# A change to a kernel

A Trainium2 kernel in Tile. Each change is traced through the code before it is run; then its result is given, and at the end why.

## The inputs

From the reference program:

~~~python
D_MODEL = 1024
BATCH = 1
SEQ = 128
DEPTH = 2
DEC_BATCH = 1
DEC_SEQ = 512
PAST_LEN = 128
GRID_W = 64
ATTN_BLOCK = 128
WINDOW = 128
SGU_CHUNK = 128
RET_CHUNK = 128
HEAD_DIM = 64
GROUP_WIDTH = D_MODEL // 4
A_HEADS = GROUP_WIDTH // HEAD_DIM
A_KV_HEADS = A_HEADS // 2
A_GROUP = A_HEADS // A_KV_HEADS
B_HEADS = 4
B_HEAD_DIM = GROUP_WIDTH // B_HEADS
C_HEADS = 4
C_HEAD_DIM = GROUP_WIDTH // C_HEADS
D_GROUPS = 4
D_GROUP_DIM = GROUP_WIDTH // D_GROUPS
POOL_WINDOWS = (2, 4, 8, 16)
D_FF = 2816
CONV_W = 3
ROPE_BASE = 10000.0
LN_EPS = 1e-5
NEG_INF = -1e30
SPLIT_SIZES = (GROUP_WIDTH, A_KV_HEADS * HEAD_DIM, A_KV_HEADS * HEAD_DIM,
               GROUP_WIDTH, GROUP_WIDTH,
               GROUP_WIDTH, GROUP_WIDTH, GROUP_WIDTH, GROUP_WIDTH, GROUP_WIDTH,
               GROUP_WIDTH)
IN_WIDTH = sum(SPLIT_SIZES)
kernel_name = "hybrid_prefix_diffusion_step"
F32 = jnp.float32
_first_inputs = setup_inputs
_narrow_inputs = setup_inputs
~~~

The reference program's inputs, by name, type and shape:

~~~text
x_prompt: float32 [1, 128, 1024]
x_sample: float32 [1, 512, 1024]
cache_attn_k: float32 [1, 2, 128, 2, 64]
cache_attn_v: float32 [1, 2, 128, 2, 64]
state_ret: float32 [1, 2, 2, 4, 64, 64]
c: float32 [1, 1024]
c_ctx: float32 [1024]
w_ada: float32 [2, 1024, 6144]
b_ada: float32 [2, 6144]
w_in: float32 [2, 1024, 2560]
w_out: float32 [2, 1024, 1024]
attn_sink: float32 [2, 4]
sgu_norm_w: float32 [2, 256]
sgu_norm_b: float32 [2, 256]
sgu_ws: float32 [2, 4, 128, 128]
sgu_bs: float32 [2, 4, 128]
ret_decay: float32 [2, 2, 4]
ret_gn_w: float32 [2, 2, 256]
pool_w: float32 [2, 4, 64, 64]
pool_scale: float32 [2, 256]
ffn_up: float32 [2, 1024, 5632]
ffn_conv_w: float32 [2, 3, 5632]
ffn_conv_b: float32 [2, 5632]
ffn_down: float32 [2, 2816, 1024]
ln_w: float32 [2, 2, 1024]
ln_b: float32 [2, 2, 1024]
~~~

## The kernel

This version passes the check below. Parts that the changes do not touch are left out, as marked.

~~~python
import math
from contextlib import ExitStack
import concourse.bass as bass
import concourse.tile as tile
from concourse import mybir
from concourse._compat import with_exitstack
F32 = mybir.dt.float32
F32R = mybir.dt.float32r
AF = mybir.ActivationFunctionType
ALU = mybir.AluOpType
AX = mybir.AxisListType
P = 128
D = 1024
KD = D // P
DEPTH = 2
NLAT = 512
DFF = 2816
KF = DFF // P
HD = 64
EPS = 1e-5
ALPHA = (2.0 * DEPTH) ** 0.25
SPLITS = (256, 128, 128, 256, 256, 256, 256, 256, 256, 256, 256)
OFFS = [sum(SPLITS[:i]) for i in range(len(SPLITS))]
O_QA, O_KA, O_VA, O_UB, O_VB, O_QC, O_KC, O_VC, O_GF, O_GB, O_PD = OFFS
POOL_WINDOWS = (2, 4, 8, 16)
W = 642
NT = 5
SPLIT_COL = 386
UW = 664
C_ID, C_BD, C_MASK, C_RELF, C_TRIF, C_RELB, C_TRIB = 0, 128, 256, 768, 896, 1024, 1152
C_IQ, C_KC, C_COS, C_SIN, C_PF = 1280, 1536, 1538, 2050, 2562
C_N = 2594
def tcol(t):
    return 0 if t == 0 else 130 + (t - 1) * P
def cond_of(t):
    return 0 if t == 0 else 1
def make_consts():
# ... lines 38 to 57 left out
    for p in range(P):
# ... lines 59 to 63 left out
        c[p, C_SIN:C_SIN + NLAT] = -s if (d % half) < 16 else s
    for g, win in enumerate(POOL_WINDOWS):
        n = P
        tt = np.arange(n)
        cnt = np.minimum(tt + win // 2, n) - np.maximum(tt - win // 2, 0)
        fac = (f32(win) / cnt.astype(f32)).astype(f32)
        rows = slice((g % 2) * HD, (g % 2) * HD + HD)
        b = C_PF + (g // 2) * 16
# ... lines 72 to 75 left out
def kernel_body(
    ctx, tc, x_prompt, x_sample, cache_k, cache_v, state_ret, c_lat, c_ctx,
    w_ada, b_ada, w_in, w_out, attn_sink, sgu_nw, sgu_nb, sgu_ws, sgu_bs, ret_decay, ret_gn_w,
    pool_w, pool_scale, ffn_up, ffn_conv_w, ffn_conv_b, ffn_down, ln_w, ln_b, consts,
    y_prompt, y_sample, new_k, new_v, new_s,
):
    nc = tc.nc
    V, S, G, T = nc.vector, nc.scalar, nc.gpsimd, nc.tensor
    load, side = nc.sync.dma_start, nc.gpsimd.dma_start
    NW, NU = 12, 23
    one = ctx.enter_context(tc.tile_pool(name="one", bufs=1))
    par = ctx.enter_context(tc.tile_pool(name="par", bufs=2))
    stg = ctx.enter_context(tc.tile_pool(name="stg", bufs=3))
    wp = ctx.enter_context(tc.tile_pool(name="wp", bufs=NW))
    up = ctx.enter_context(tc.tile_pool(name="up", bufs=NU))
    sm = ctx.enter_context(tc.tile_pool(name="sm", bufs=8))
    pp = ctx.enter_context(tc.tile_pool(name="pp", bufs=8, space=bass.MemoryType.PSUM))
    drm = ctx.enter_context(tc.tile_pool(name="drm", bufs=2, space=bass.MemoryType.DRAM))
    cnt = [0]
    def nm(p):
        cnt[0] += 1
        return f"{p}{cnt[0]}"
    def unit(shape, name="u"):
        u = up.tile([P, UW], F32, tag="u", name=nm(name))[:, 0:math.prod(shape[1:])]
        if len(shape) == 3:
            u = u.rearrange("p (a b) -> p a b", b=shape[2])
        elif len(shape) == 4:
            u = u.rearrange("p (a b c) -> p a b c", b=shape[2], c=shape[3])
        return u
    def small(n, name="s"):
        return sm.tile([P, n], F32, tag=f"s{n}", name=nm(name))
    def bank(n=512, name="m"):
        return pp.tile([P, 512], F32, tag="m", name=nm(name))[:, 0:n]
    ident = one.tile([P, P], F32, name="ident")
    bd = one.tile([P, P], F32, name="bd")
    epsb = one.tile([P, 1], F32, name="epsb")
    mhalf = one.tile([P, 4], F32, name="mhalf")
    zero = one.tile([P, 2 * KD], F32, name="zero")
    hh = one.tile([P, KD, W], F32R, name="hh")
    hl = one.tile([P, KD, W], F32R, name="hl")
    y8 = one.tile([P, KD, W], F32, name="y8")
    cs = one.tile([P, KD, 2], F32, name="cs")
    scT = one.tile([P, KD, 32], F32, name="scT")
# ... lines 119 to 125 left out
    class Cols:
        n = 2
        def __init__(self, src, c0, regroup=False):
            self.src, self.c0, self.regroup = src, c0, regroup
        def dma(self):
            self.st = stg.tile([P, KD, 256], F32, tag="st", name=nm("st"))
            load(out=self.st, in_=self.src[:, self.c0:self.c0 + 256].rearrange("(k p) c -> p k c", p=P))
        def view(self, u):
            if self.regroup:
                v = self.st.rearrange("p k (kv g d) -> p k kv g d", kv=2, g=2)[:, :, :, u, :]
                return v, (KD, P), lambda w: w.rearrange("p k (kv d) -> p k kv d", kv=2)
            return self.st[:, :, u * P:(u + 1) * P], (KD, P), None
    class Vals(Cols):
        def view(self, u):
            return self.st[:, 4 * u:4 * u + 4, :], (4, 256), None
    class Rows:
        def __init__(self, chunks):
            self.chunks, self.n = chunks, len(chunks) // 2
        def dma(self):
            self.st = stg.tile([P, 4, 512], F32, tag="st", name=nm("st"))
            for j, pieces in enumerate(self.chunks):
                for p0, p1, ap in pieces:
                    load(out=self.st[p0:p1, j, :], in_=ap)
        def view(self, u):
            return self.st[:, 2 * u:2 * u + 2, :], (2, 512), None
    class Later:
        n = 0
        def __init__(self, dma):
            self.dma = dma
    class AdaStage:
        n = 0
        def __init__(self, l, b, k):
            self.l, self.b, self.k = l, b, k
        def dma(self):
            self.st = stg.tile([P, 4, 512], F32, tag="st", name=nm("st"))
            wv = w_ada[self.l].rearrange("(p k) (j n) -> k p j n", k=KD, n=512)
            load(out=self.st, in_=wv[self.k][:, 4 * self.b:4 * self.b + 4, :])
    def split(view, shape, sub, eng):
        wh = wp.tile([P] + list(shape), F32R, tag="w", name=nm("wh"))
        wl = wp.tile([P] + list(shape), F32R, tag="w", name=nm("wl"))
        oh, of, ol = wh, wh.bitcast(F32), wl
        if sub is not None:
            oh, of, ol = sub(oh), sub(of), sub(ol)
        S.activation(out=oh, in_=view, func=AF.Copy)
        eng.tensor_tensor(out=ol, in0=view, in1=of, op=ALU.subtract)
        return wh, wl
    class Stream:
        NB = 3
        def __init__(self):
            self.stages, self.i_dma, self.i_split, self.u_split = [], 0, 0, 0
            self.ready, self.live = [], 0
            self.pool_share = self.clock = self.count = 0
        def add(self, *st):
            self.stages += st
        def start(self):
            while self.i_dma < min(self.NB, len(self.stages)):
                self._dma()
        def _dma(self):
            if self.i_dma < len(self.stages):
                st = self.stages[self.i_dma]
                st.dma()
                st.born = self.clock
                self.i_dma += 1
        def advance(self, limit=99, age=2):
            self.clock += 1
            while self.i_split < self.i_dma and limit > 0:
                st = self.stages[self.i_split]
                if isinstance(st, Later):
                    self.i_split += 1
                    self._dma()
                    continue
                if isinstance(st, AdaStage):
                    if self.clock - st.born < age:
                        break
                    ada_step(st)
                    self.i_split += 1
                    self._dma()
                    limit -= 1
                    continue
                if self.live >= NW // 2:
                    break
                self.count += 1
                eng = G if self.pool_share and self.count % self.pool_share == 0 else V
                self.ready.append(split(*st.view(self.u_split), eng))
                self.live += 1
                limit -= 1
                self.u_split += 1
                if self.u_split == st.n:
                    self.i_split += 1
                    self.u_split = 0
                    self._dma()
        def take(self):
            while not self.ready:
                self.advance(1, 0)
            return self.ready.pop(0)
        def free(self, n=1, limit=99):
            self.live -= n
            self.advance(limit)
    ws = Stream()
    class Ada:
        pass
    adas = {}
    def ada_new(l):
        a = Ada()
        a.modT = par.tile([P, 4, KD, 2], F32, tag="modT", name=nm("modT"))
        a.scratch = drm.tile([2, 2, D], F32, tag="gs", name=nm("gs"))
        adas[l] = a
    def ada_step(st):
        l, b, k = st.l, st.b, st.k
        if l not in adas:
            ada_new(l)
        a = adas[l]
        if k == 0:
            a.row = unit([P, 512], name="row")
            G.memset(a.row, 0.0)
            src = b_ada[l, 2048 * b:2048 * (b + 1)].rearrange("(j n) -> j n", n=512)
            for j in range(4):
                side(out=a.row[32 * j:32 * j + 2, :], in_=src[j].partition_broadcast(2))
            a.ps = bank(name="ada")
        for j in range(4):
            T.matmul(a.ps[32 * j:32 * j + 32, :], scT[:, k, :], st.st[:, j, :],
                     start=(k == 0), stop=(k == KD - 1), tile_position=(0, 32 * j))
        if k == KD - 1:
            V.tensor_tensor(out=a.row, in0=a.ps, in1=a.row, op=ALU.add)
            pending.append([2, lambda: ada_finish(a, b)])
    pending = []
    def flush(now=False):
        for p in list(pending):
            p[0] -= 1
            if now or p[0] <= 0:
                pending.remove(p)
                p[1]()
    def ada_finish(a, b):
        for gate, j0 in {0: [], 1: [(0, 0)], 2: [(1, 2)]}[b]:
            for jj in range(2):
                j = j0 + jj
                side(out=a.scratch[gate, :, jj * 512:(jj + 1) * 512], in_=a.row[32 * j:32 * j + 2, :])
        pt = bank(name="adaT")
        ptv = pt.rearrange("p (q j c) -> p q j c", q=4, j=4)
        for q in range(4):
            T.transpose(pt[:, q * P:(q + 1) * P], a.row[:, q * P:(q + 1) * P], ident)
        for j0, s in {0: [(0, 0), (2, 1)], 1: [(2, 2)], 2: [(0, 3)]}[b]:
            for jj in range(2):
                V.tensor_copy(out=a.modT[:, s, 4 * jj:4 * jj + 4, :], in_=ptv[:, :, j0 + jj, 0:2])
    def gate_tiles(a, gate, h):
        out = []
        for cnd in range(2):
            g = unit([P, 512], name="gate")
            side(out=g, in_=a.scratch[gate, cnd, h * 512:(h + 1) * 512].partition_broadcast(P))
            out.append(g)
        return out
    def params(l):
        rows = unit([P, P], name="prow")
        side(out=rows[0:16, :], in_=ln_w[l].rearrange("a (m p) -> (a m) p", p=P))
        side(out=rows[16:32, :], in_=ln_b[l].rearrange("a (m p) -> (a m) p", p=P))
        side(out=rows[32:34, :], in_=pool_scale[l].rearrange("(m p) -> m p", p=P))
        side(out=rows[34:38, :], in_=ret_gn_w[l].rearrange("a (m p) -> (a m) p", p=P))
        cr = unit([P, 2, P], name="crow")
        side(out=cr[0:88, 0, :], in_=ffn_conv_w[l, 0:2].rearrange("t (f p) -> (t f) p", p=P))
        side(out=cr[0:44, 1, :], in_=ffn_conv_w[l, 2].rearrange("(f p) -> f p", p=P))
        side(out=cr[44:88, 1, :], in_=ffn_conv_b[l].rearrange("(f p) -> f p", p=P))
        return rows, cr
    def params_tiles():
        return (par.tile([P, 38], F32, tag="prm", name=nm("prm")),
                par.tile([P, 4, 44], F32, tag="cwT", name=nm("cwT")))
    def params2(rc, prm, cwT):
        rows, cr = rc
        pt = bank(name="prT")
        T.transpose(pt[:, 0:38], rows[0:38, :], ident[0:38, 0:38])
        T.transpose(pt[:, 128:216], cr[0:88, 0, :], ident[0:88, 0:88])
        T.transpose(pt[:, 256:344], cr[0:88, 1, :], ident[0:88, 0:88])
        V.tensor_copy(out=prm, in_=pt[:, 0:38])
        V.tensor_copy(out=cwT[:, 0:2, :], in_=pt[:, 128:216].rearrange("p (t f) -> p t f", t=2))
        V.tensor_copy(out=cwT[:, 2:4, :], in_=pt[:, 256:344].rearrange("p (t f) -> p t f", t=2))
    def mods(a, prm_ln, which):
        sh, sc = a.modT[:, 2 * which], a.modT[:, 2 * which + 1]
        s = par.tile([P, KD, 2], F32, tag=f"ms{which}", name=nm("ms"))
        V.tensor_scalar(out=s, in0=sc, scalar1=1.0, scalar2=None, op0=ALU.add)
        if prm_ln is None:
            return s, sh
        w, bb = prm_ln
        bcol = par.tile([P, KD, 2], F32, tag=f"mb{which}", name=nm("mb"))
        V.tensor_tensor(out=bcol, in0=s, in1=bb.unsqueeze(2).to_broadcast([P, KD, 2]), op=ALU.mult)
        V.tensor_tensor(out=bcol, in0=bcol, in1=sh, op=ALU.add)
        V.tensor_tensor(out=s, in0=s, in1=w.unsqueeze(2).to_broadcast([P, KD, 2]), op=ALU.mult)
        return s, bcol
    def rstd_of(var, name="rs"):
        v = small(1, name + "v")
        V.tensor_scalar(out=v, in0=var, scalar1=EPS, scalar2=None, op0=ALU.add)
        r = small(1, name)
        G.tensor_tensor(out=r, in0=v, in1=mhalf[:, 0:1], op=ALU.pow)
        return r
    xs = {}
    res = {}
    stats = {}
    def load_res(src, h, only=None, dma=None):
        for t in range(NT) if only is None else (only,):
            x = unit([P, 512], name="xr")
            (dma or side)(out=x, in_=src(t)[:, h * 512:(h + 1) * 512])
            xs[t, h] = x
    def gated(t, ps, gates):
        tmp = unit([P, 512], name="rt")
        V.tensor_tensor(out=tmp, in0=ps, in1=gates[cond_of(t)], op=ALU.mult)
        return tmp
    def resid(t, h, ps, gates, scaled, tmp=None):
        x = xs[t, h]
        if tmp is None:
            tmp = gated(t, ps, gates)
        if scaled:
            V.tensor_tensor(out=x, in0=x, in1=tmp, op=ALU.add)
        else:
            V.scalar_tensor_tensor(out=x, in0=x, scalar=ALPHA, in1=tmp, op0=ALU.mult, op1=ALU.add)
        if h == 0:
            stats[t] = sm.tile([P, 2, 6], F32, tag="bn", name=nm("bn"))
        V.bn_stats(out=stats[t][:, h, :], in_=x)
    def moments(t):
        mv = small(2, "mv")
        V.bn_aggr(out=mv, in_=stats[t])
        v = small(1, "ve")
        V.tensor_scalar(out=v, in0=mv[:, 1:2], scalar1=EPS, scalar2=None, op0=ALU.add)
        r = small(1, "r")
        G.tensor_tensor(out=r, in0=v, in1=mhalf[:, 0:1], op=ALU.pow)
        return mv, r
    def norm(t):
        mv, r = moments(t)
        neg = small(1, "neg")
        V.tensor_scalar(out=neg, in0=mv[:, 0:1], scalar1=-1.0, scalar2=None, op0=ALU.mult)
        nb = small(1, "nb")
        G.tensor_tensor(out=nb, in0=neg, in1=r, op=ALU.mult)
        rn[t] = (r, nb)
    rn = {}
    def normalize(t):
        r, nb = rn.pop(t)
        for h in range(2):
            S.activation(out=xs[t, h], in_=xs[t, h], func=AF.Identity, scale=r, bias=nb)
    def norm_out(t, lnwb, dst):
        mv, r = moments(t)
        lw, lb = lnwb
        for h in range(2):
            x = xs.pop((t, h))
            V.scalar_tensor_tensor(out=x, in0=x, scalar=mv[:, 0:1], in1=lw[h], op0=ALU.subtract, op1=ALU.mult)
            V.scalar_tensor_tensor(out=x, in0=x, scalar=r, in1=lb[h], op0=ALU.mult, op1=ALU.add)
            load(out=dst(t)[:, h * 512:(h + 1) * 512], in_=x)
    def ln_bcast(l, i):
        out = []
        for src in (ln_w, ln_b):
            hs = []
            for h in range(2):
                u = unit([P, 512], name="lnb")
                side(out=u, in_=src[l, i, h * 512:(h + 1) * 512].partition_broadcast(P))
                hs.append(u)
            out.append(hs)
        return out
    def ln_scale(lnwb):
        for hs in lnwb:
            for u in hs:
                G.tensor_scalar(out=u, in0=u, scalar1=ALPHA, scalar2=None, op0=ALU.mult)
    def affine(t, h, lnwb, dst):
        lw, lb = lnwb
        x = xs.pop((t, h))
        G.tensor_tensor(out=x, in0=x, in1=lw[h], op=ALU.mult)
        G.tensor_tensor(out=x, in0=x, in1=lb[h], op=ALU.add)
        side(out=dst[t][:, h * 512:(h + 1) * 512], in_=x)
    def to_h(t, sb):
        s, b = sb
        c = cond_of(t)
        c0 = tcol(t)
        pts = []
        for half in range(2):
            pt = bank(name="hT")
            for q in range(4):
                T.transpose(pt[:, q * P:(q + 1) * P], xs[t, half][:, q * P:(q + 1) * P], ident)
            pts.append(pt)
        h32 = [unit([P, 4, P], name="h32") for _ in range(2)]
        for half in range(2):
# ... lines 401 to 407 left out
                    S.activation(out=dst, in_=src, func=AF.Identity, scale=s[:, m, c:c + 1], bias=b[:, m, c:c + 1])
            if half == 0:
                S.activation(out=hh[:, 0:4, c0:c0 + P], in_=h32[0], func=AF.Copy)
        V.tensor_tensor(out=hl[:, 0:4, c0:c0 + P], in0=h32[0], in1=hhf[:, 0:4, c0:c0 + P], op=ALU.subtract)
        V.tensor_copy(out=hh[:, 4:8, c0:c0 + P], in_=h32[1])
        V.tensor_tensor(out=hl[:, 4:8, c0:c0 + P], in0=h32[1], in1=hhf[:, 4:8, c0:c0 + P], op=ALU.subtract)
    GA, GB = (0, SPLIT_COL), (SPLIT_COL, W)
    def fm_mms(us, lo, hi):
        pss = [bank(hi - lo, name="fm") for _ in us]
        for k in range(KD):
            for (wh, wl), ps in zip(us, pss):
                T.matmul(ps, wh[:, k, :], hh[:, k, lo:hi], start=(k == 0), stop=False)
                T.matmul(ps, wl[:, k, :], hh[:, k, lo:hi], start=False, stop=False)
                T.matmul(ps, wh[:, k, :], hl[:, k, lo:hi], start=False, stop=(k == KD - 1))
        return pss
    def fm_mm(u, lo, hi):
        return fm_mms([u], lo, hi)[0]
    class Mix:
        pass
    def attn_setup(m, l):
# ... lines 428 to 433 left out
        m.sink = par.tile([P, 4], F32, tag="sink", name=nm("sink"))
# ... lines 435 to 439 left out
    def attn_setup2(m):
        pt = bank(P, name="ckT")
        T.transpose(pt, m.ck, ident)
        V.tensor_copy(out=m.ckT, in_=pt)
    def ret_setup(m, l):
# ... lines 445 to 448 left out
        dec = par.tile([P, 8], F32, tag="dec", name=nm("dec"))
        side(out=dec, in_=ret_decay[l].rearrange("a h -> (a h)").partition_broadcast(P))
        s0s = []
        for d in range(2):
            s0 = sm.tile([P, 2, HD], F32, tag="S", name=nm("S"), bufs=10)
            side(out=s0, in_=state_ret[0, l, d].rearrange("(p a) d e -> (a d) p e", a=2))
            s0s.append(s0)
        yield
        ab = small(8, "ab")
        V.tensor_scalar(out=ab, in0=dec, scalar1=-1.0, scalar2=None, op0=ALU.mult)
        V.tensor_tensor(out=ab, in0=ab, in1=dec, op=ALU.min)
        tt = small(8, "tt")
        S.activation(out=tt, in_=ab, func=AF.Exp)
# ... lines 462 to 474 left out
        lgb = par.tile([P, 8], F32, tag="lgb", name=nm("lgb"))
        V.tensor_scalar(out=lgb, in0=dec, scalar1=0.0, scalar2=None, op0=ALU.min)
        V.tensor_tensor(out=lgb, in0=lgb, in1=acc, op=ALU.subtract)
        lgp = par.tile([P, 4], F32, tag="lgp", name=nm("lgp"))
# ... lines 479 to 481 left out
        m.st = [{}, {}]
# ... lines 483 to 506 left out
        m.cd = par.tile([P, 4], F32, tag="cd", name=nm("cd"))
        S.activation(out=m.cd, in_=lgp, func=AF.Exp, scale=float(P))
        m.kd = par.tile([P, 8], F32, tag="kd", name=nm("kd"))
# ... lines 510 to 528 left out
    def pool_setup(m, l):
        m.pw = par.tile([P, 2, HD], F32, tag="pw", name=nm("pw"))
        side(out=m.pw, in_=pool_w[l].rearrange("(t a) c d -> (a c) t d", a=2))
        m.pf = par.tile([P, 2, 2, 8], F32, tag="pf", name=nm("pf"))
        side(out=m.pf, in_=consts[:, C_PF:C_PF + 32].rearrange("p (t e c) -> p t e c", t=2, e=2))
    SWAP = [(i + 16) % 32 for i in range(32)]
    def rope(m, raw):
        sw = unit([P, NLAT], name="sw")
        V.stream_shuffle(out=sw, in_=raw[:, 130:W], mask=SWAP)
        V.tensor_tensor(out=sw, in0=sw, in1=m.sin, op=ALU.mult)
        G.tensor_tensor(out=raw[:, 130:W], in0=raw[:, 130:W], in1=m.cos, op=ALU.mult)
        V.tensor_tensor(out=raw[:, 130:W], in0=raw[:, 130:W], in1=sw, op=ALU.add)
# ... lines 541 to 554 left out
    def attn_block(m, t):
        c0 = tcol(t)
# ... lines 557 to 565 left out
        for kv in range(2):
            r0 = kv * HD
            for g in range(2):
# ... lines 569 to 572 left out
                while i < nb:
                    kind, bt = blocks[i]
                    w = 2 if kind == "k" and t > 0 and i + 1 < nb and blocks[i + 1] == ("k", bt + 1) else 1
                    rhs = m.ckT[r0:r0 + HD, :] if kind == "c" else m.k[r0:r0 + HD, tcol(bt):tcol(bt) + w * P]
                    T.matmul(ps[:, i * P:(i + w) * P], q, rhs, start=True, stop=True, tile_position=(r0, 0))
                    i += w
                Pt = unit([P, n], name="P")
# ... lines 580 to 582 left out
                else:
                    V.tensor_tensor_reduce(out=Pt, in0=ps, in1=m.mask[:, moff:moff + n], scale=1.0, scalar=-3.0e38,
                                           op0=ALU.add, op1=ALU.max, accum_out=mx[:, h:h + 1])
                Ps.append(Pt)
            if kv == 0:
                yield
# ... lines 589 to 604 left out
        for kv in range(2):
            yield
            for b0 in range(0, nb, 2):
                bs_ = list(range(b0, min(b0 + 2, nb)))
                pt = bank(len(bs_) * 256, name="PT")
                for i, b in enumerate(bs_):
                    for g in range(2):
                        T.transpose(pt[:, (2 * i + g) * P:(2 * i + g + 1) * P],
                                    Ps[kv * 2 + g][:, b * P:(b + 1) * P], ident)
                PT = unit([P, len(bs_) * 256], name="PTs")
# ... lines 615 to 620 left out
        yield
        po = bank(256, name="po")
        for b in range(nb):
            kind, bt = blocks[b]
            for kv in range(2):
                vv = (m.cv if kind == "c" else m.v[:, bt, :])[:, kv * HD:(kv + 1) * HD]
                T.matmul(po[kv * HD:(kv + 1) * HD, :], vv, PTs[kv, b],
                         start=(b == 0), stop=(b == nb - 1), tile_position=(0, kv * HD))
        S.activation(out=y8[:, 0:2, c0:c0 + P], in_=po.rearrange("p (g q) -> p g q", g=2), func=AF.Copy)
    def tm_mm(t, units):
        ps = bank(256, name="tm")
        c0 = tcol(t)
        for k in range(KD):
            wh, wl = units[k // 4]
            T.matmul(ps, hh[:, k, c0:c0 + P], wh[:, k % 4, :], start=(k == 0), stop=False)
            T.matmul(ps, hh[:, k, c0:c0 + P], wl[:, k % 4, :], start=False, stop=False)
            T.matmul(ps, hl[:, k, c0:c0 + P], wh[:, k % 4, :], start=False, stop=(k == KD - 1))
        return ps
    def vb_out(m, t, ps):
        bn = sm.tile([P, 6], F32, tag="bn1", name=nm("bn1"))
        V.bn_stats(out=bn, in_=ps)
# ... lines 642 to 668 left out
    def sgu(m):
        for t0, n in ((0, 1), (1, 4)):
            for p in range(2):
                ps = bank(n * P, name="sg")
                for i in range(n):
                    for a in range(2):
                        h = 2 * p + a
                        T.matmul(ps[a * HD:(a + 1) * HD, i * P:(i + 1) * P], m.vn[t0 + i][:, h * HD:(h + 1) * HD],
                                 m.wsT[:, h, :], start=True, stop=True, tile_position=(0, a * HD))
                c0 = tcol(t0)
                V.tensor_tensor(out=y8[:, 2 + p, c0:c0 + n * P].rearrange("p (n i) -> p n i", n=n),
                                in0=ps.rearrange("p (n i) -> p n i", n=n),
                                in1=m.bs[:, p:p + 1, :].to_broadcast([P, n, P]), op=ALU.add)
    def sgu_gate(p, ps, lo, hi):
        for a, b in ((lo, min(hi, P)), (max(lo, 130), hi)):
            if a < b:
                V.tensor_tensor(out=y8[:, 2 + p, a:b], in0=ps[:, a - lo:b - lo], in1=y8[:, 2 + p, a:b], op=ALU.mult)
    def ret_step(m, d, t, kv):
        s1 = sm.tile([P, 2, HD], F32, tag="S", name=nm("S"), bufs=10)
        for p in range(2):
            V.scalar_tensor_tensor(out=s1[:, p, :], in0=m.st[d][t][:, p, :],
                                   scalar=m.cd[:, d * 2 + p:d * 2 + p + 1],
                                   in1=kv[:, p, :], op0=ALU.mult, op1=ALU.add)
        return s1
    def ret_states(m, l):
        kvp = {}
        prev = None
        def products(t, kt, dirs):
# ... lines 697 to 715 left out
            elif t > 1:
                kk = sm.tile([P, 2, HD], F32, tag="S", name=nm("KV"), bufs=10)
# ... lines 718 to 738 left out
        c0 = tcol(t)
# ... lines 740 to 776 left out
        on = unit([P, 2, 2, P], name="on")
# ... lines 778 to 790 left out
    def pool_in(ps_a, ps_b):
        x = unit([P, 664], name="px")
        for a, b in ((0, 8), (136, 144), (656, 664)):
            G.memset(x[:, a:b], 0.0)
        S.activation(out=x[:, 8:136], in_=ps_a[:, 0:P], func=AF.Copy)
        S.activation(out=x[:, 144:400], in_=ps_a[:, 130:386], func=AF.Copy)
        S.activation(out=x[:, 400:656], in_=ps_b, func=AF.Copy)
        return x
    def pool_mix(m, prm, pt, x):
        n = 664
        lo, hi = 1, n
        s = unit([P, n], name="p2")
        G.tensor_tensor(out=s[:, 1:n], in0=x[:, 0:n - 1], in1=x[:, 1:n], op=ALU.add)
        levels = {2: s}
        for w, sh in ((4, 1), (8, 2), (16, 4)):
            if w > POOL_WINDOWS[2 * pt + 1]:
                break
            lo, hi = lo + sh, hi - sh
            s2 = unit([P, n], name=f"p{w}")
            prev = levels[w // 2]
            G.tensor_tensor(out=s2[:, lo:hi], in0=prev[:, lo - sh:hi - sh], in1=prev[:, lo + sh:hi + sh], op=ALU.add)
            levels[w] = s2
        y = unit([P, n], name="py")
# ... lines 814 to 824 left out
        yield
        while m.scored < NT:
            yield
        for c, k, yo in ((8, P, 0), (144, NLAT, 130)):
            ps = bank(k, name="pp")
            for a in range(2):
                r = slice(a * HD, (a + 1) * HD)
                T.matmul(ps[r, :], m.pw[r, pt, :], y[r, c:c + k], start=True, stop=True,
                         tile_position=(a * HD, a * HD))
            S.activation(out=y8[:, 6 + pt, yo:yo + k], in_=ps, func=AF.Copy, scale=prm[:, 32 + pt:33 + pt])
    lanes, late = [], []
    def lane(*gens):
        lanes.append(list(gens))
    def tick():
        flush()
        if late:
            late.pop(0)()
        for ln in list(lanes):
            while ln:
                try:
                    next(ln[0])
                    break
                except StopIteration:
                    ln.pop(0)
                    if ln:
                        continue
                    break
            if not ln:
                lanes.remove(ln)
    def mixers(l, m, prm):
# ... lines 855 to 857 left out
        raws = [y8[:, 0, :], y8[:, 1, :], unit([P, W], name="k"), unit([P, W], name="v")]
        us = [ws.take(), ws.take()]
        pss = fm_mms(us, *GA)
        for i in range(4):
            if i > 1:
                us.append(ws.take())
                pss.append(fm_mm(us[i], *GA))
            S.activation(out=raws[i][:, 0:SPLIT_COL], in_=pss[i], func=AF.Copy)
            yield "start"
            ws.advance()
        attn_setup2(m)
        lane(ret_setup(m, l))
        for i in range(4):
            ps = fm_mm(us[i], *GB)
            S.activation(out=raws[i][:, SPLIT_COL:W], in_=ps, func=AF.Copy)
            if i < 3:
# ... lines 874 to 877 left out
        def keep(o):
            u = ws.take()
            ps = fm_mm(u, *GA)
            S.activation(out=o[:, 0:SPLIT_COL], in_=ps, func=AF.Copy)
            tick()
            ps = fm_mm(u, *GB)
            V.tensor_copy(out=o[:, SPLIT_COL:W], in_=ps)
            ws.free()
            tick()
            return o
        def vals(fn):
            u2 = [ws.take(), ws.take()]
            for t in range(NT):
                fn(m, t, tm_mm(t, u2))
                if t == NT - 1:
                    ws.free(2)
                tick()
        m.kc = [y8[:, 6, :], y8[:, 7, :]]
        u = ws.take()
        ps = fm_mm(u, *GA)
        S.activation(out=m.kc[0][:, 0:SPLIT_COL], in_=ps, func=AF.Copy)
        tick()
        ps = fm_mm(u, *GB)
# ... lines 901 to 906 left out
        ps = fm_mm(u, *GA)
# ... lines 908 to 910 left out
        ps = fm_mm(u, *GB)
# ... lines 912 to 950 left out
        for p in range(2):
            sgu_gate(p, pa[p], *GA)
        while lanes:
            tick()
        y_split(0)
# ... lines 956 to 961 left out
    def y_split(t):
        c = slice(tcol(t), tcol(t) + P)
        S.activation(out=hh[:, :, c], in_=y8[:, :, c], func=AF.Copy)
        V.tensor_tensor(out=hl[:, :, c], in0=y8[:, :, c], in1=hhf[:, :, c], op=ALU.subtract)
    def conv_a(cwT, f, ps):
        n = SPLIT_COL
        o = unit([P, W], name="cv")
        S.activation(out=o[:, 0:n], in_=ps, func=AF.Identity, scale=cwT[:, 1, f:f + 1], bias=cwT[:, 3, f:f + 1])
        V.scalar_tensor_tensor(out=o[:, 1:n], in0=ps[:, 0:n - 1], scalar=cwT[:, 0, f:f + 1], in1=o[:, 1:n],
                               op0=ALU.mult, op1=ALU.add)
        V.scalar_tensor_tensor(out=o[:, 0:n - 1], in0=ps[:, 1:n], scalar=cwT[:, 2, f:f + 1], in1=o[:, 0:n - 1],
                               op0=ALU.mult, op1=ALU.add)
        bnd = small(1, "bnd")
        V.tensor_scalar(out=bnd, in0=ps[:, n - 1:n], scalar1=cwT[:, 0, f:f + 1], scalar2=cwT[:, 3, f:f + 1],
                        op0=ALU.mult, op1=ALU.add)
        return o, bnd
    def conv_b(cwT, f, ps, o, bnd):
        n = W - SPLIT_COL
        ob = o[:, SPLIT_COL:W]
        S.activation(out=ob[:, 1:n], in_=ps[:, 1:n], func=AF.Identity, scale=cwT[:, 1, f:f + 1], bias=cwT[:, 3, f:f + 1])
        V.scalar_tensor_tensor(out=ob[:, 0:1], in0=ps[:, 0:1], scalar=cwT[:, 1, f:f + 1], in1=bnd,
                               op0=ALU.mult, op1=ALU.add)
        V.scalar_tensor_tensor(out=ob[:, 1:n], in0=ps[:, 0:n - 1], scalar=cwT[:, 0, f:f + 1], in1=ob[:, 1:n],
                               op0=ALU.mult, op1=ALU.add)
        V.scalar_tensor_tensor(out=o[:, SPLIT_COL - 1:W - 1], in0=ps, scalar=cwT[:, 2, f:f + 1],
                               in1=o[:, SPLIT_COL - 1:W - 1], op0=ALU.mult, op1=ALU.add)
    def wout_chunk(l, k, h):
        c = slice(h * 512, h * 512 + 512)
        if k >= 2:
            return [(0, P, w_out[l, k * P:(k + 1) * P, c])]
        return [(kv * HD, kv * HD + HD, w_out[l, kv * P + k * HD:kv * P + (k + 1) * HD, c]) for kv in range(2)]
    for k in range(KD):
        ws.add(AdaStage(0, 0, k))
    def x_rest():
        for t in (3, 4):
            load_res(x_in, 0, t, load)
            load_res(x_in, 1, t, load)
    for l in range(DEPTH):
        win = w_in[l]
        fill = [AdaStage(0, b, k) for b in (1, 2) for k in range(KD)] if l == 0 else []
        for st, n in ((Cols(win, O_QA, True), 0), (Cols(win, O_KA), 0), (Cols(win, O_KC), 0), (Vals(win, O_VC), 1),
                      (Cols(win, O_QC), 2), (Cols(win, O_GF), 2), (Cols(win, O_GB), 3), (Cols(win, O_PD), 3),
                      (Vals(win, O_VB), 3), (Cols(win, O_UB), 2)):
            ws.add(st)
            if l == 0 and st.c0 == O_KA:
                ws.add(Later(x_rest))
            ws.add(*fill[:n])
            fill = fill[n:]
        for h in range(2):
            for k0 in (0, 4):
                ws.add(Rows([wout_chunk(l, k, h) for k in range(k0, k0 + 4)]))
        fill = [AdaStage(l + 1, b, k) for b in range(3) for k in range(KD)] if l + 1 < DEPTH else []
        for fp in range(KF // 2):
            ws.add(Cols(ffn_up[l], fp * 256), *fill[:1])
            ws.add(Cols(ffn_up[l], DFF + fp * 256), *fill[1:2 if fp else 3])
            fill = fill[2 if fp else 3:]
        ws.add(*fill)
        for h in range(2):
            for k0 in range(0, KF, 4):
                ws.add(Rows([[(0, P, ffn_down[l, k * P:(k + 1) * P, h * 512:h * 512 + 512])]
                             for k in range(k0, min(k0 + 4, KF))]))
    def x_in(t):
        return x_prompt[0] if t == 0 else x_sample[0, (t - 1) * P:t * P, :]
    def y_out(t):
        return y_prompt[0] if t == 0 else y_sample[0, (t - 1) * P:t * P, :]
    def x_fm(t):
        for h in range(2):
            pt = bank(name="xT")
            for q in range(4):
                T.transpose(pt[:, q * P:(q + 1) * P], xs[t, h][:, q * P:(q + 1) * P], ident)
            dst = y8[:, 4 * h:4 * h + 4, tcol(t):tcol(t) + P]
            if h == 0:
                V.tensor_copy(out=dst, in_=pt.rearrange("p (q c) -> p q c", q=4))
            else:
                S.activation(out=dst, in_=pt.rearrange("p (q c) -> p q c", q=4), func=AF.Copy)
    def h_first(segs, between=None):
        prev = None
        for k in list(range(KD)) + [None]:
            if k is not None:
                for c, a, b in segs:
                    sc_, sh_ = sb[0][:, k, c:c + 1], sb[1][:, k, c:c + 1]
                    S.activation(out=hh[:, k, a:b], in_=y8[:, k, a:b], func=AF.Identity, scale=sc_, bias=sh_)
                    (V, G)[k % 2].tensor_scalar(out=y8[:, k, a:b], in0=y8[:, k, a:b], scalar1=sc_, scalar2=sh_,
                                                op0=ALU.mult, op1=ALU.add)
            if prev is not None:
                for c, a, b in segs:
                    V.tensor_tensor(out=hl[:, prev, a:b], in0=y8[:, prev, a:b], in1=hhf[:, prev, a:b],
                                    op=ALU.subtract)
            prev = k
            if between:
                between(k)
    load(out=cs[:, :, 0], in_=c_ctx.rearrange("(p k) -> p k", k=KD))
    load(out=cs[:, :, 1], in_=c_lat[0].rearrange("(p k) -> p k", k=KD))
    side(out=ident, in_=consts[:, C_ID:C_ID + P])
    for t in range(3):
        load_res(x_in, 0, t, load)
        load_res(x_in, 1, t, load)
    ws.start()
    S.activation(out=scT[:, :, 0:2], in_=cs, func=AF.Silu)
    for t in range(3):
        ws.advance(1, 0)
        x_fm(t)
    ws.advance(KD - 3, 0)
    rc = params(0)
    flush(True)
    sb = mods(adas[0], None, 0)
    ws.advance(1)
    h_first(((0, 0, P), (1, 130, SPLIT_COL)), lambda k: ws.advance(1) if k in (3, 7) else None)
    prm, cwT = params_tiles()
    late += [lambda: (x_fm(3), x_fm(4)), lambda: h_first(((1, SPLIT_COL, W),)), lambda: params2(rc, prm, cwT)]
    side(out=bd, in_=consts[:, C_BD:C_BD + P])
    for l in range(DEPTH):
        m = Mix()
        for i, _ in enumerate(mixers(l, m, prm)):
            if i and late:
                late.pop(0)()
        xd = drm.tile([NT, P, D], F32, tag="xd", name=nm("xd"))
        src = x_in if l == 0 else (lambda t, x=xd_prev: x[t])
        gates = [gate_tiles(adas[l], 0, 0)]
        load_res(src, 0)
        gates.append(gate_tiles(adas[l], 0, 1))
        load_res(src, 1)
        lnb = ln_bcast(l, 0)
        for h in range(2):
            if h == 1:
                sf = mods(adas[l], (prm[:, 0:8], prm[:, 16:24]), 1)
                ln_scale(lnb)
            us = [ws.take() for _ in range(4)]
            for t in range(NT):
                c0 = tcol(t)
                if h == 0 and 0 < t < NT - 1:
                    y_split(t + 1)
                ps = bank(name="wo")
                for k in range(KD):
                    wh, wl = us[k // 2]
                    T.matmul(ps, hh[:, k, c0:c0 + P], wh[:, k % 2, :], start=(k == 0), stop=False)
                    T.matmul(ps, hh[:, k, c0:c0 + P], wl[:, k % 2, :], start=False, stop=False)
                    T.matmul(ps, hl[:, k, c0:c0 + P], wh[:, k % 2, :], start=False, stop=(k == KD - 1))
                    if h == 0 and t == NT - 1 and k % 2 == 1:
                        ws.free()
                    if h == 1 and k == 1:
                        if t > 1:
                            to_h(t - 2, sf)
# ... lines 1105 to 1113 left out
        LAG = 3
        act, outs, queue = [], {}, []
        nu = 2 * KF
        order = []
        for fp in range(KF // 2):
            order += [(0, 2 * fp), (0, 2 * fp + 1), (1, 2 * fp), (1, 2 * fp + 1)]
        def act_split(k, a, b):
            S.activation(out=hh[:, k % KD, a:b], in_=act[k][:, a:b], func=AF.Copy)
            V.tensor_tensor(out=hl[:, k % KD, a:b], in0=act[k][:, a:b], in1=hhf[:, k % KD, a:b], op=ALU.subtract)
        def finish_b(item, then=None):
# ... lines 1124 to 1129 left out
            if br == 1:
                a, g = outs.pop((0, f)), outs.pop((1, f))
                S.activation(out=a, in_=a, func=AF.Silu)
                dst = y8[:, f - KF + KD, :] if f >= KF - KD else unit([P, W], name="act")
                G.tensor_tensor(out=dst, in0=a, in1=g, op=ALU.mult)
                act.append(dst)
            ws.free()
            flush()
        for i, (br, f) in enumerate(order):
            u = ws.take()
            ps = fm_mm(u, *GA)
            for _ in range(0 if i == 0 else 1 if i < 3 else 2):
                if late:
                    late.pop(0)()
            o, bnd = conv_a(cwT, br * KF + f, ps)
            queue.append(((br, f), u, o, bnd))
            if len(queue) > LAG:
                finish_b(queue.pop(0))
        EARLY = 4
        def early_rest():
            for j in range(EARLY):
                act_split(j, SPLIT_COL, W)
        for j in range(EARLY):
            act_split(j, 0, P)
            act_split(j, 130, SPLIT_COL)
            if queue:
                finish_b(queue.pop(0), early_rest if len(queue) == 0 else None)
        nxt = l + 1 < DEPTH
        gates = gate_tiles(adas[l], 1, 0)
        load_res(lambda t: xd[t], 0)
        if nxt:
            rc = params(l + 1)
            sb = mods(adas[l + 1], (prm[:, 8:16], prm[:, 24:32]), 0)
        xd_prev = drm.tile([NT, P, D], F32, tag="xd", name=nm("xd"))
        TAIL, FIRST = 8, 2
        steps = [(h, k) for h in range(2) for k in range(KF)]
        def prep(i):
            if i < len(steps):
                k = steps[i][1]
                act_split(k, 0, P)
                act_split(k, 130, W)
        AHEAD, done = 6, EARLY
        us = {}
        def dmm(ps, t, k):
            c0 = tcol(t)
            wh, wl = us[k // 2]
            s_ = k % KD
            T.matmul(ps, hh[:, s_, c0:c0 + P], wh[:, k % 2, :], start=(k == 0), stop=False)
            T.matmul(ps, hh[:, s_, c0:c0 + P], wl[:, k % 2, :], start=False, stop=False)
            T.matmul(ps, hl[:, s_, c0:c0 + P], wh[:, k % 2, :], start=False, stop=(k == KF - 1))
        for h in range(2):
            pss = [bank(name="dn") for _ in range(NT)]
            us = {}
            cut = KF if h == 0 else KF - TAIL
            for k in range(KF):
                if k % 2 == 0:
                    us[k // 2] = ws.take()
                if k >= cut or k < FIRST - 1:
                    continue
                if k == FIRST - 1:
                    for ts in (range(3), range(3, NT)):
# ... lines 1191 to 1193 left out
                else:
                    for t in range(NT):
                        dmm(pss[t], t, k)
                if h == 0 and k == KF - 1:
                    tmps = [gated(t, pss[t], gates) for t in range(2)] + [None] * 3
                if k % 2 == 1:
                    ws.free()
                while done < min(len(steps), h * KF + k + 1 + AHEAD):
                    prep(done)
                    done += 1
                if h == 1 and owed:
                    owed.pop(0)()
                if h == 1 and k == 7 and nxt:
                    prm2, cwT2 = params_tiles()
                    params2(rc, prm2, cwT2)
                if h == 1 and k == 9:
                    gates = gate_tiles(adas[l], 1, 1)
                    load_res(lambda t, x=xd: x[t], 1)
                if h == 1 and k == 11:
                    lnb = ln_bcast(l, 1)
                if h == 1 and k == cut - 1 and nxt:
                    ln_scale(lnb)
            while h == 1 and done < len(steps):
                prep(done)
                done += 1
            if h == 0:
                owed = [lambda t=t, ps=pss[t], g=gates, x=tmps[t]: resid(t, 0, ps, g, True, x) for t in range(NT)]
                owed.pop(0)()
                owed.pop(0)()
# ... lines 1223 to 1242 left out
_INS = ['x_prompt', 'x_sample', 'cache_attn_k', 'cache_attn_v', 'state_ret', 'c', 'c_ctx',
# ... lines 1244 to 1246 left out
_OUTS = [(1, P, D), (1, NLAT, D), (1, DEPTH, P, 2, HD), (1, DEPTH, P, 2, HD), (1, DEPTH, 2, 4, HD, HD)]
def kernel(**inputs):
# ... lines 1249 to 1256 left out
    for name, a in feeds:
        a = _np.ascontiguousarray(a)
        arrays[f"in_{name}_dram"] = a
        args.append(nc.dram_tensor(f"in_{name}_dram", a.shape, _mybir.dt.from_np(a.dtype), kind="ExternalInput").ap())
    for i, shape in enumerate(_OUTS):
        args.append(nc.dram_tensor(f"out_{i}_dram", shape, F32, kind="ExternalOutput").ap())
# ... lines 1263 to 1267 left out
~~~

## The check

Each version is built for the chip and then run in the instruction-level simulator with its race detector on. The run must end, and the outputs must be finite and agree with the reference within bounds. A version can fail by a data race, a semaphore race, a deadlock, NaN or inf, wrong values, a read of memory that it has not written, or a refusal by the build. The simulator fills memory that was never written with NaN and refuses most reads of bytes that still belong to an earlier tile. Tile gives a tile its slot at its first write; tiles of one tag take their slots in the order in which the code first writes them, while other ready work may be reordered; a deadlock over slots is found when the kernel is built. The race detector takes semaphore waits and drains, with what follows from them, as order. Queue order serves between TensorE's matmuls and transposes, except in the row-tile case below; on another engine it does not order a compute instruction's write after an earlier compute instruction's read, whatever the distance. It also counts as data races, when nothing orders them, two engines on one PSUM bank and 32-partition quadrant, reads included; two matmuls from different row tiles of one tiling mode into one bank and quadrant; and two Pool instructions in which different Q7 cores both read or both write the same 16 partitions, the cores being counted from each operand's start partition. A wait on an engine's compute instruction covers its earlier compute instructions. Most reads of SBUF or PSUM bytes last written under another tensor's name are refused, padding included.

## Change 1, to the kernel above

~~~diff
--- before.py
+++ after.py
@@ -85,7 +85,7 @@
     NW, NU = 12, 23
     one = ctx.enter_context(tc.tile_pool(name="one", bufs=1))
     par = ctx.enter_context(tc.tile_pool(name="par", bufs=2))
-    stg = ctx.enter_context(tc.tile_pool(name="stg", bufs=3))
+    stg = ctx.enter_context(tc.tile_pool(name="stg", bufs=2))
     wp = ctx.enter_context(tc.tile_pool(name="wp", bufs=NW))
     up = ctx.enter_context(tc.tile_pool(name="up", bufs=NU))
     sm = ctx.enter_context(tc.tile_pool(name="sm", bufs=8))
@@ -149,7 +149,6 @@
         def view(self, u):
             return self.st[:, 2 * u:2 * u + 2, :], (2, 512), None
     class Later:
-        n = 0
         def __init__(self, dma):
             self.dma = dma
     class AdaStage:
@@ -157,7 +156,8 @@
         def __init__(self, l, b, k):
             self.l, self.b, self.k = l, b, k
         def dma(self):
-            self.st = stg.tile([P, 4, 512], F32, tag="st", name=nm("st"))
+            tag = "ad" if (self.l, self.b) != (0, 0) or self.k % 3 == 0 else "st"
+            self.st = stg.tile([P, 4, 512], F32, tag=tag, name=nm("st"), bufs=1 if tag == "ad" else 2)
             wv = w_ada[self.l].rearrange("(p k) (j n) -> k p j n", k=KD, n=512)
             load(out=self.st, in_=wv[self.k][:, 4 * self.b:4 * self.b + 4, :])
     def split(view, shape, sub, eng):
@@ -169,41 +169,24 @@
         S.activation(out=oh, in_=view, func=AF.Copy)
         eng.tensor_tensor(out=ol, in0=view, in1=of, op=ALU.subtract)
         return wh, wl
+    pe = [0]
     class Stream:
-        NB = 3
         def __init__(self):
-            self.stages, self.i_dma, self.i_split, self.u_split = [], 0, 0, 0
+            self.stages, self.there, self.u_split = [], [], 0
             self.ready, self.live = [], 0
-            self.pool_share = self.clock = self.count = 0
+            self.pool_share = self.count = 0
         def add(self, *st):
             self.stages += st
-        def start(self):
-            while self.i_dma < min(self.NB, len(self.stages)):
-                self._dma()
-        def _dma(self):
-            if self.i_dma < len(self.stages):
-                st = self.stages[self.i_dma]
+        def dma(self):
+            while self.stages and isinstance(self.stages[0], Later):
+                self.stages.pop(0).dma()
+            if self.stages:
+                st = self.stages.pop(0)
                 st.dma()
-                st.born = self.clock
-                self.i_dma += 1
-        def advance(self, limit=99, age=2):
-            self.clock += 1
-            while self.i_split < self.i_dma and limit > 0:
-                st = self.stages[self.i_split]
-                if isinstance(st, Later):
-                    self.i_split += 1
-                    self._dma()
-                    continue
-                if isinstance(st, AdaStage):
-                    if self.clock - st.born < age:
-                        break
-                    ada_step(st)
-                    self.i_split += 1
-                    self._dma()
-                    limit -= 1
-                    continue
-                if self.live >= NW // 2:
-                    break
+                self.there.append(st)
+        def advance(self, limit=99):
+            while self.there and limit > 0 and self.live < NW // 2:
+                st = self.there[0]
                 self.count += 1
                 eng = G if self.pool_share and self.count % self.pool_share == 0 else V
                 self.ready.append(split(*st.view(self.u_split), eng))
@@ -211,17 +194,35 @@
                 limit -= 1
                 self.u_split += 1
                 if self.u_split == st.n:
-                    self.i_split += 1
+                    self.there.pop(0)
                     self.u_split = 0
-                    self._dma()
+                    self.dma()
         def take(self):
             while not self.ready:
-                self.advance(1, 0)
+                self.advance(1)
             return self.ready.pop(0)
         def free(self, n=1, limit=99):
             self.live -= n
             self.advance(limit)
-    ws = Stream()
+            ap.pump()
+    class AdaPump:
+        AGE, REST = 14000, 6000
+        def __init__(self):
+            self.stages, self.cur, self.mark = [], None, 0
+        def pump(self, now=False):
+            if self.cur is not None:
+                if now or pe[0] - self.mark >= self.AGE:
+                    ada_step(self.cur)
+                    self.cur, self.mark = None, pe[0]
+            elif self.stages and (now or pe[0] - self.mark >= self.REST):
+                self.cur, self.mark = self.stages.pop(0), pe[0]
+                self.cur.dma()
+        def until(self, l, b):
+            while (self.stages and (self.stages[0].l, self.stages[0].b) <= (l, b)) or \
+                    (self.cur is not None and (self.cur.l, self.cur.b) <= (l, b)):
+                self.pump(True)
+            flush(True)
+    ws, ap = Stream(), AdaPump()
     class Ada:
         pass
     adas = {}
@@ -236,12 +237,13 @@
             ada_new(l)
         a = adas[l]
         if k == 0:
+            a.ps = bank(name="ada")
+        if k == KD - 3:
             a.row = unit([P, 512], name="row")
             G.memset(a.row, 0.0)
             src = b_ada[l, 2048 * b:2048 * (b + 1)].rearrange("(j n) -> j n", n=512)
             for j in range(4):
                 side(out=a.row[32 * j:32 * j + 2, :], in_=src[j].partition_broadcast(2))
-            a.ps = bank(name="ada")
         for j in range(4):
             T.matmul(a.ps[32 * j:32 * j + 32, :], scT[:, k, :], st.st[:, j, :],
                      start=(k == 0), stop=(k == KD - 1), tile_position=(0, 32 * j))
@@ -414,6 +416,7 @@
     GA, GB = (0, SPLIT_COL), (SPLIT_COL, W)
     def fm_mms(us, lo, hi):
         pss = [bank(hi - lo, name="fm") for _ in us]
+        pe[0] += len(us) * 3 * KD * (hi - lo)
         for k in range(KD):
             for (wh, wl), ps in zip(us, pss):
                 T.matmul(ps, wh[:, k, :], hh[:, k, lo:hi], start=(k == 0), stop=False)
@@ -629,6 +632,7 @@
         S.activation(out=y8[:, 0:2, c0:c0 + P], in_=po.rearrange("p (g q) -> p g q", g=2), func=AF.Copy)
     def tm_mm(t, units):
         ps = bank(256, name="tm")
+        pe[0] += 3 * KD * 256
         c0 = tcol(t)
         for k in range(KD):
             wh, wl = units[k // 4]
@@ -837,6 +841,7 @@
         lanes.append(list(gens))
     def tick():
         flush()
+        ap.pump()
         if late:
             late.pop(0)()
         for ln in list(lanes):
@@ -990,36 +995,28 @@
         if k >= 2:
             return [(0, P, w_out[l, k * P:(k + 1) * P, c])]
         return [(kv * HD, kv * HD + HD, w_out[l, kv * P + k * HD:kv * P + (k + 1) * HD, c]) for kv in range(2)]
-    for k in range(KD):
-        ws.add(AdaStage(0, 0, k))
     def x_rest():
         for t in (3, 4):
             load_res(x_in, 0, t, load)
             load_res(x_in, 1, t, load)
     for l in range(DEPTH):
         win = w_in[l]
-        fill = [AdaStage(0, b, k) for b in (1, 2) for k in range(KD)] if l == 0 else []
-        for st, n in ((Cols(win, O_QA, True), 0), (Cols(win, O_KA), 0), (Cols(win, O_KC), 0), (Vals(win, O_VC), 1),
-                      (Cols(win, O_QC), 2), (Cols(win, O_GF), 2), (Cols(win, O_GB), 3), (Cols(win, O_PD), 3),
-                      (Vals(win, O_VB), 3), (Cols(win, O_UB), 2)):
-            ws.add(st)
-            if l == 0 and st.c0 == O_KA:
-                ws.add(Later(x_rest))
-            ws.add(*fill[:n])
-            fill = fill[n:]
+        ws.add(Cols(win, O_QA, True), Cols(win, O_KA))
+        if l == 0:
+            ws.add(Later(x_rest))
+        ws.add(Cols(win, O_KC), Vals(win, O_VC), Cols(win, O_QC), Cols(win, O_GF), Cols(win, O_GB),
+               Cols(win, O_PD), Vals(win, O_VB), Cols(win, O_UB))
         for h in range(2):
             for k0 in (0, 4):
                 ws.add(Rows([wout_chunk(l, k, h) for k in range(k0, k0 + 4)]))
-        fill = [AdaStage(l + 1, b, k) for b in range(3) for k in range(KD)] if l + 1 < DEPTH else []
         for fp in range(KF // 2):
-            ws.add(Cols(ffn_up[l], fp * 256), *fill[:1])
-            ws.add(Cols(ffn_up[l], DFF + fp * 256), *fill[1:2 if fp else 3])
-            fill = fill[2 if fp else 3:]
-        ws.add(*fill)
+            ws.add(Cols(ffn_up[l], fp * 256), Cols(ffn_up[l], DFF + fp * 256))
         for h in range(2):
             for k0 in range(0, KF, 4):
                 ws.add(Rows([[(0, P, ffn_down[l, k * P:(k + 1) * P, h * 512:h * 512 + 512])]
                              for k in range(k0, min(k0 + 4, KF))]))
+        for b in range(3):
+            ap.stages += [AdaStage(l, b, k) for k in range(KD)]
     def x_in(t):
         return x_prompt[0] if t == 0 else x_sample[0, (t - 1) * P:t * P, :]
     def y_out(t):
@@ -1056,12 +1053,18 @@
     for t in range(3):
         load_res(x_in, 0, t, load)
         load_res(x_in, 1, t, load)
-    ws.start()
+    first, ap.stages = ap.stages[:KD], ap.stages[KD:]
+    for st in first[:3]:
+        st.dma()
     S.activation(out=scT[:, :, 0:2], in_=cs, func=AF.Silu)
-    for t in range(3):
-        ws.advance(1, 0)
-        x_fm(t)
-    ws.advance(KD - 3, 0)
+    for k in range(KD):
+        ada_step(first[k])
+        if k < KD - 3:
+            first[k + 3].dma()
+        elif k % 3:
+            ws.dma()
+        if k < 3:
+            x_fm(k)
     rc = params(0)
     flush(True)
     sb = mods(adas[0], None, 0)
@@ -1077,6 +1080,7 @@
                 late.pop(0)()
         xd = drm.tile([NT, P, D], F32, tag="xd", name=nm("xd"))
         src = x_in if l == 0 else (lambda t, x=xd_prev: x[t])
+        ap.until(l, 1)
         gates = [gate_tiles(adas[l], 0, 0)]
         load_res(src, 0)
         gates.append(gate_tiles(adas[l], 0, 1))
@@ -1084,6 +1088,7 @@
         lnb = ln_bcast(l, 0)
         for h in range(2):
             if h == 1:
+                ap.until(l, 2)
                 sf = mods(adas[l], (prm[:, 0:8], prm[:, 16:24]), 1)
                 ln_scale(lnb)
             us = [ws.take() for _ in range(4)]
@@ -1159,6 +1164,7 @@
         load_res(lambda t: xd[t], 0)
         if nxt:
             rc = params(l + 1)
+            ap.until(l + 1, 0)
             sb = mods(adas[l + 1], (prm[:, 8:16], prm[:, 24:32]), 0)
         xd_prev = drm.tile([NT, P, D], F32, tag="xd", name=nm("xd"))
         TAIL, FIRST = 8, 2
~~~

### Trace

**Step 1. The diff in order.**
- `stg` falls from 3 to 2 slots. `Later.n` goes.
- `AdaStage.dma` uses tag `"ad"` (bufs=1) or `"st"` (bufs=2).
- `Stream` keeps a list `there`. Its `dma()` runs `Later` stages on the way. The clock and age are gone. `free` also pumps `ap`.
- `AdaPump` is new: `AGE`, `REST`, `until`, and the counter `pe[0]`.
- In `ada_step`, `a.ps` is taken at k == 0 and `a.row` (tag u) at k == 5.
- `fm_mms` and `tm_mm` count columns; `tick` pumps.
- The stage lists carry no Ada fill; 48 Ada stages go to `ap.stages`.
- The prologue runs `first[0..7]` by hand.
- `until` calls stand before the gates, before `sf`, and before the next layer's `sb`.

**Step 2. Space and operands.** `[P, 4, 512]` and `[P, KD, 256]` fp32 are both 8192 bytes per partition. Before: 3 × 8192 = 24576. After: 2 `st` + 1 `ad` = 24576. There is no growth. `bufs=` on a tile call is already used with `sm.tile(..., bufs=10)`, and 2 for `st` equals the pool's value. No engine instruction has a new operand form.

**Step 3. Do the prologue stages fit their slots?** Tags by k: 0, 3, 6 are `ad`; 1, 2, 4, 5, 7 are `st`. First come DMAs 0 (ad), 1 and 2 (st).
- k=0: step 0, then DMA 3 into `ad`, whose reader was just written.
- k=1: step 1, DMA 4 (st). k=2: step 2, DMA 5 (st).
- k=3: DMA 6 (ad). k=4: DMA 7 (st), after step 4's reads.
- k=5: step 5, `5 % 3` = 2, so `ws.dma()` takes W0 (QA) into 5's slot.
- k=6: `6 % 3` = 0, nothing. k=7: W1 (KA) into 7's slot.

Every slot's last reader precedes its next writer in the code. `there` ends with two stages.

**Step 4. Is x_rest still ahead of its readers?** `ws.advance(1)` splits W0's unit 0. `between(3)` splits unit 1, W0 is popped, and `dma()` runs `x_rest`, then loads KC into W0's slot. `x_fm(3)` is in `late`, reached only inside the mixers loop at i ≥ 1. So `xs[3, h]` exists first.

**Step 5. Can `take` spin?** `advance` needs `there` non-empty and `live < 6`. Each popped stage pulls the next, so `there` holds two until the list ends. Units freed are the same as before, and Ada stages no longer block the list. Twelve `wp` tiles serve six units. No spin appears.

**Step 6. Is each modulation ready when read?** `ada_finish` for b=0 fills modT 0 and 1; b=1 fills 2 and gate 0; b=2 fills 3 and gate 1. `flush(True)` before the first `mods` covers (0,0). `ap.until(l, 1)` precedes `gate_tiles(adas[l], 0, 0)`. `ap.until(l, 2)` precedes `sf`, and so gate 1. `ap.until(l + 1, 0)` precedes `sb`. `until` also drains `cur` and ends with `flush(True)`. `a.row` is memset whole at k=5, filled by `side`, and added to `a.ps` at k=7: all its bytes are written.

**Step 7. Does the single `ad` slot close on itself?** `pump` holds one `cur`: DMA, then `ada_step`, then `cur = None` before another DMA. Two are never live in code order. The first pumped stage follows step 6 of the prologue, the last earlier reader.

**Step 8. Where does the ada bank stay open?** Layer 0's FFN: `until(0, 2)` sets or leaves `mark`, and the `wo` loop adds nothing to `pe[0]`. Assuming `finish_b` makes its GB product by `fm_mm` (unseen lines), a unit counts 9264 + 6144 = 15408. Free 1 (i=3) starts (1,0,0); free 2 steps it; so on. Free 41 (i=43) starts the 21st stage, (1,2,4). The drain adds 6144 a time: 6144, 12288, then 18432 ≥ 14000 at free 44, which steps it. Thus 21 steps are done: b=2 stands at k=4. `until(1, 0)` finds nothing to do. The bank `ada` of b=2 is held through the whole down phase, where `pe[0]` does not move. `row` is not yet taken.

**Step 9. Do the banks then deadlock?** At h=1, old `pss[2..4]` still wait for `owed`, since 0 and 1 were released by `gated`. Five new `dn` banks are written at k=1 (inner lines left out). That makes 3 + 5 + 1 = 9 on 8 slots. Does the ninth wait in a cycle? The last `dn` tile needs `resid(2)` to read its old bank. That VectorE work reads the old `pss[2]`, gates and `xs`, and depends on no new matmul. Its `rt` unit is next in tag-u order. Other ready work may be scheduled past the waiting matmul, so the bank is released. A stall, not a cycle. Later `prT` at k=7 makes 5 + 1 + 1 = 7.

**Step 10. And the units at that place?** 14 acts (22 less 8 in `y8`) + 2 gates + 5 `xs` + 2 in `rc` = 23, exactly NU. With `row` it would be 24; step 8 puts `row` after this phase, at k=5 in layer 1's mixers. Even one more would only delay `cr`, first needed at h=1 k=7, while acts are freed by `prep` from h=0 k=16 on.

**Step 11. The other held places.** There 4 gates, 10 `xs` and 4 `lnb` make 18; a `row` and an `rt` make 20 of 23. The mixers' own peak of units and banks lies partly in left-out lines; the older schedule also kept a row and a bank open there, for longer per group in the row's case.

**Step 12. Order and PSUM bits.** The four matmuls at `(0, 32 * j)` are column tiles of one row tile, each in its own quadrant. The PSUM page of the Trainium skill limits a `first_mm` clear to the bank and the written quadrants, and no other tile shares that bank while it is held. VectorE reads it only after k=7, under Tile's semaphores. No new unordered pair arises.

**Step 13. Weighing.** No fault was followed to an end. The riskiest new access is the ada bank kept across the down phase; `owed.pop(0)()`, independent of the new matmuls, closes it. Remaining risk is a slot cycle in the mixers or in the unprinted tail. A pass is forecast.

Verdict before the run: it passes the check (chance of passing: 75 in 100).

### Result

The version deadlocked.

~~~text
DeadlockException: Deadlock detected!
Tile wh935_7001 (needed by I-7003, InstActivation from kernel.py::169) is waiting for a slot of tag 'w' of pool 'wp' (bufs=12); all of that tag's slots are held by wh911_6723, wh913_6765, wh916_6812, wh918_6854, wh921_6901, wh925_6947, wl912_6724, wl914_6766, wl917_6813, wl919_6855, wl922_6902, wl926_6948.
Tile dn934_6970 (needed by I-6992, InstMatmult from kernel.py::1183) is waiting for a slot of tag 'm' of pool 'pp' (bufs=8); all of that tag's slots are held by ada820_5786, dn895_6455, dn896_6456, dn897_6457, dn930_6966, dn931_6967, dn932_6968, dn933_6969.
Tile st943_7061 (needed by I-7062, InstDMACopy from kernel.py::148) is waiting for a slot of tag 'st' of pool 'stg' (bufs=2); all of that tag's slots are held by st920_6858, st927_6951.
If the tiles on a line above must be live at the same time, raise bufs= for their tag or give some of them another tag.
  line 1269, in kernel: with _tile.TileContext(nc) as tc, tc.manual_schedule():
~~~

## Trying a fix

The bank line is the root. `ada820` is the b=2 group that step 8 left at k=4. `dn895` to `dn897` are the old `pss[2..4]`; `dn930` to `dn933` are four new banks, and `dn934` is a ninth on 8 slots. `resid` of tile 2 is coded only after the k=1 matmuls and after `ws.free()`, whose split `wh935` needs weights that those matmuls release. Its VectorE subtract stands before `resid`, so step 9's escape does not open; `st943` waits behind those splits. `AdaPump`'s pacing set this off: the old list ended with `ws.add(*fill)` before the down weights. The repair tried here is to close the whole group before the `dn` banks. Doing it after `params(l + 1)` would make `row` unit 24 of 23, so it is put earlier, here before `gate_tiles`.

~~~diff
--- before.py
+++ after.py
@@ -1161,9 +1161,10 @@
                 finish_b(queue.pop(0), early_rest if len(queue) == 0 else None)
         nxt = l + 1 < DEPTH
+        if nxt:
+            ap.until(l + 1, 2)
         gates = gate_tiles(adas[l], 1, 0)
         load_res(lambda t: xd[t], 0)
         if nxt:
             rc = params(l + 1)
-            ap.until(l + 1, 0)
             sb = mods(adas[l + 1], (prm[:, 8:16], prm[:, 24:32]), 0)
         xd_prev = drm.tile([NT, P, D], F32, tag="xd", name=nm("xd"))
~~~

With all 24 stages of layer 1 closed, the down phase holds 3 old and 5 new banks: 8 of 8, as before the change. At the new call 14 acts and one `row` make 15 of 23 units, and `ada` with `adaT` needs two banks. Layer 1 then opens no ada bank. `modT` keeps two slots for two layers. The remaining risk is a race or slot shortage in later code that the deadlock hid, partly unprinted. Chance of passing: 86 in 100.

The patched version passed the check.

The run confirms that closing the group before the down phase cures the fault for the check; the patched version was not run on a chip. It gives up pacing for what remains of layer 1's Ada stages, three by step 8's count. "Its VectorE subtract" assumes `pool_share` unset in left-out lines, and "b=2" and "15 of 23" also lean on such lines. That the call had to stand before `params(l + 1)` was not tested alone.

## Why change 1 failed

A slot is free only after its tile's last use, and that use must not stand behind work that waits for the blocked tile. Outside `until`, `pump` goes by `pe[0]`, to which `dmm` adds nothing, so an open group lasts through the down phase. That VectorE kept the code's order is inferred.

On a chip. The build stops while the instructions are being ordered, so no program exists and nothing reaches a chip.

The trace in hindsight. Step 9 went wrong. It found the right nine banks, then closed on "Other ready work may be scheduled past the waiting matmul, so the bank is released". It checked the data that `resid(2)` reads, but not what stands before it in the code. At k == 0 the `continue` skips the pop as well, so no old bank beyond the first two is released before all five new ones are first written.

The printed kernel showed how tight this was: with no Ada bank open there, 3 + 5 already filled 8 exactly.

Step 10's "would only delay" was likewise not checked against the order on each engine, and no run here tests it. Step 13 named the fatal bank as the riskiest access and closed it with the very `owed.pop(0)()` that was stuck. Step 8's held bank agrees with the message, which does not name its group.

To carry over. When a change lets an accumulator stay open into another phase, count its bank with that phase's peak; if the total exceeds the slots, check that the releasing instruction does not stand in code behind work, such as a weight split, that itself waits for the blocked matmul.
